# A change to a kernel

A Trainium2 kernel in Tile. Each change is traced through the code before it is run; then its result is given, and at the end why.

## The inputs

From the reference program:

~~~python
D_MODEL = 1024
BATCH = 1
SEQ = 256
DEPTH = 2
GRID_W = 64
CTX_LEN = 256
N_MIXERS = 2
NORM_EPS = 1e-6
RW_HEAD = 64
RW_HEADS = D_MODEL // RW_HEAD
DECAY_LORA = 64
AAA_LORA = 64
GATE_LORA = 128
LNX_EPS = 64e-5
DA_HEADS = 8
DA_HEAD = D_MODEL // (2 * DA_HEADS)
QBLOCK = 128
ROPE_BASE = 10000.0
ROPE_FREQS = DA_HEAD // 4
N_GROUPS = 4
EXPERTS_PER_GROUP = 8
TOP_K_IN_GROUP = 2
D_EXPERT = D_MODEL // 4
kernel_name = 'hybrid_rwkv7_diffattn_hmoe_prefix_dit'
~~~

The reference program's inputs, by name, type and shape:

~~~text
x: float32 [1, 256, 1024]
c: float32 [1, 1024]
ctx: float32 [1, 256, 1024]
c_ctx: float32 [1024]
norm1_g: float32 [2, 1024]
norm2_g: float32 [2, 1024]
w_mod: float32 [2, 1024, 6144]
b_mod: float32 [2, 6144]
rw_mu: float32 [1, 6, 1024]
rw_w_rkv: float32 [1, 3, 1024, 1024]
rw_w0: float32 [1, 2, 1024]
rw_w1: float32 [1, 2, 1024, 64]
rw_w2: float32 [1, 2, 64, 1024]
rw_a0: float32 [1, 2, 1024]
rw_a1: float32 [1, 2, 1024, 64]
rw_a2: float32 [1, 2, 64, 1024]
rw_g1: float32 [1, 1024, 128]
rw_g2: float32 [1, 128, 1024]
rw_k_k: float32 [1, 1024]
rw_k_a: float32 [1, 1024]
rw_r_k: float32 [1, 16, 64]
rw_lnx_g: float32 [1, 1024]
rw_lnx_b: float32 [1, 1024]
rw_w_o: float32 [1, 1024, 1024]
da_w_qkv: float32 [1, 1024, 3072]
da_q_norm_g: float32 [1, 64]
da_k_norm_g: float32 [1, 64]
da_lam_q1: float32 [1, 64]
da_lam_k1: float32 [1, 64]
da_lam_q2: float32 [1, 64]
da_lam_k2: float32 [1, 64]
da_subln_g: float32 [1, 128]
da_w_o: float32 [1, 1024, 1024]
moe_router_g: float32 [2, 1024, 4]
moe_router_g_b: float32 [2, 4]
moe_router_e: float32 [2, 4, 1024, 8]
moe_router_e_b: float32 [2, 4, 8]
moe_w_gate: float32 [2, 4, 8, 1024, 256]
moe_w_up: float32 [2, 4, 8, 1024, 256]
moe_w_down: float32 [2, 4, 8, 256, 1024]
~~~

## The kernel

This version passes the check below. Parts that the changes do not touch are left out, as marked.

~~~python
import math
from contextlib import ExitStack
import numpy as np
import concourse.bass as bass
import concourse.tile as tile
from concourse import mybir
F32 = mybir.dt.float32
F32R = mybir.dt.float32r
BF16 = mybir.dt.bfloat16
I32 = mybir.dt.int32
AF = mybir.ActivationFunctionType
OP = mybir.AluOpType
AX = mybir.AxisListType
PSUM = bass.MemoryType.PSUM
P = 128
D = 1024
KT = D // P
NC_ = 256
T = 512
CH = 64
NCH = T // CH
# ... lines 22 to 90 left out
def _rope():
# ... lines 92 to 99 left out
    for r in range(P):
        j = r % 64
        ax, hf, f = j // 32, (j % 32) // 16, j % 16
# ... lines 103 to 106 left out
STATIC = (2, 6)
CST = {}
SCAN_CST = ("mgk0", "mgk1", "qm", "eye", "smask")
def _consts():
# ... lines 111 to 142 left out
    for which in range(2):
        off = 0
        out = []
        for n, v in c.items():
# ... lines 147 to 151 left out
            out.append(v)
        parts.append(np.concatenate(out, 1))
    return parts
_consts()
AT_POS = dict(
    core=[16, 22, 29, 34, 34, 39],
    next=[4, 5, 11, 15, 18],
# ... lines 159 to 226 left out
c7 d7 c7 d7 c7 d7 y7 w c7 d7 c7 d7 y7 w c7 d7 c7 d7 y7 w y7*2 c7 w d7 c7*2 d7*2 y7 w c7 d7 c7 d7 y7 w c7 d7 c7 d7 y7
w c7 d7 c7 d7 c7 d7 y7 w c7 d7 c7 d7 y7 w c7 d7 c7 d7 y7 w y7*2 c7 w d7 c7 d7 y7 w c7 d7 c7 d7 y7 w c7*2 d7*2 y7*3 w
n7*3 w n7*2 w n7 w n7 w*2 n7 w*2 n7*2 w n7*2 w n7*2 w*2
"""
def scan_order():
    for w in SCAN.split():
        n, _, m = w.partition("*")
        for _ in range(int(m or 1)):
# ... lines 235 to 241 stand in the diff
        two = [([(0, 64), (1, 64)], 0), ([(6, 64), (7, 64)], 256)]
        four = [([(2 + i, 32) for i in range(4)], 128)] + [([(8 + 4 * j + i, 32) for i in range(4)], 384 + 128 * j)
                                                          for j in range(6)]
    else:
        big = [([(2 + i, 96), (30 + i, 32)], 128 + 128 * i) for i in range(2)]
        two = [([(0, 64), (1, 64)], 0)] + [([(4 + 2 * i, 64), (5 + 2 * i, 64)], 384 + 128 * i) for i in range(5)]
        four = [([(14 + 4 * j + i, 32) for i in range(4)], 1024 + 128 * j) for j in range(4)]
    kinds = dict(A=big, P=two, Q=four)
    return [kinds[c].pop(0) for c in ORDER[layer]]
def expert_loads(layer):
    return [(r, c) for es, _ in expert_units(layer) for c in range(3) for r, _ in es]
class Ring:
    def __init__(self):
        self.got, self.todo, self.pools = {}, [], []
    def third(self, dtype=F32):
        self.pools.append(self.pools.pop(0))
        pool, tag, bufs = self.pools[-1]
        return pool.tile([P, 2048], dtype, name="ring", tag=tag, bufs=bufs)
# ... lines 260 to 266 left out
class Prog:
# ... lines 268 to 275 left out
    def cst(self, n):
        i, o, w = CST[n]
        return (self.consts2 if i else self.consts)[:, o:o + w]
    def vec(self, n, p):
        return self.vecs[:, VEC[n] + p:VEC[n] + p + 1]
    def gemv_bank(self, *a, **k):
        for _ in self.gemv_steps(*a, **k):
            pass
    def gemv_steps(self, layer, b, wpool, pspool, spool, tags=(("gv_ps", 1), ("gv_pm", 1)), wb=2, cut=1,
# ... lines 285 to 295 left out
        for i, (k, u) in enumerate(steps):
            nxt = load(i + 1) if i + 1 < len(steps) else None
            for g in range(4):
                nc.tensor.matmul(ps[32 * g:32 * g + 32, u * n:(u + 1) * n], self.cst_c[:, k, :], w[:, g, :],
                                 start=(i == 0), stop=(k == 7), skip_group_check=True)
# ... lines 301 to 303 left out
        nc.scalar.copy(rows, ps)
        yield
        pm = pspool.tile([P, 4, 4, 2], F32, name="gv_pm", tag=tags[1][0], bufs=tags[1][1])
        for s in range(4):
            nc.tensor.matmul(pm[:, s].rearrange("p g r -> p (g r)"), rows[:, s * P:(s + 1) * P],
                             self.cst("sel"), start=True, stop=True)
# ... lines 310 to 379 left out
    def rwkv(self):
        tc, nc, A = self.tc, self.nc, self.A
        with ExitStack() as es:
# ... lines 383 to 400 left out
            xp = self.es.enter_context(tc.tile_pool(name="xp", bufs=1, side="right"))
# ... lines 402 to 404 left out
    def open_stream(self, pool):
        self.xp = pool
        self.X = [pool.tile([P, KT, NC_], F32, name=f"X{s}", tag=f"X{s}") for s in range(2)]
# ... lines 408 to 411 left out
    def rwkv_features(self):
# ... lines 413 to 415 left out
        with ExitStack() as es:
            fa = es.enter_context(tc.tile_pool(name="f_a", bufs=1))
            pp = es.enter_context(tc.tile_pool(name="f_ps", bufs=2, space=PSUM))
            xT = fa.tile([P, KT, T], F32, name="xT")
            nc.sync.dma_start(xT, A["xT"])
            ss = pp.tile([P, T], F32, name="ss", tag="ss", bufs=1)
# ... lines 422 to 424 left out
                nc.tensor.matmul(ss, self.cst("ones"), sq, start=(k == 0), stop=(k == 7))
# ... lines 426 to 479 left out
    def rwkv_scan_body(self):
# ... lines 481 to 483 left out
        ident = self.cst("ident")
        HS = (slice(0, 64), slice(64, 128))
        with ExitStack() as es:
            sb = es.enter_context(tc.tile_pool(name="s_sb", bufs=1))
            ps = es.enter_context(tc.tile_pool(name="s_ps", bufs=1, space=PSUM))
# ... lines 489 to 498 left out
            EP = sb.tile([P, 2, 2, NCH, CH + 1], F32, name="EP")
# ... lines 500 to 547 left out
            def feats(p, st, first=False):
# ... lines 549 to 556 left out
                at2 = sb.tile([P, 2, T], F32, name="at", tag="at", bufs=1)
# ... lines 558 to 566 left out
                def sides(z):
                    ep, em = EP[:, z, 0], EP[:, z, 1]
# ... lines 569 to 725 left out
                    t = ps.tile([P, 4, P], F32, name="tp", tag="g", bufs=3)
# ... lines 727 to 758 left out
            def solve(p, st):
# ... lines 760 to 765 left out
                X = sb.tile([P, T], F32, name="X", tag="X", bufs=1).rearrange("p (t c) -> p t c", c=16)
# ... lines 767 to 771 left out
                hf = (slice(0, 16), slice(16, 32))
# ... lines 773 to 810 left out
                tp = ps.tile([P, 16, 32], F32, name="tl", tag="sv", bufs=1)
# ... lines 812 to 829 left out
                xp = ps.tile([P, 2, NCH, 32], F32, name="xp", tag="sv", bufs=1)
# ... lines 831 to 882 left out
                py = st["py"] = ps.tile([P, T], F32, name="py", tag="py", bufs=1)
# ... lines 884 to 954 left out
                    o = ps.tile([P, T], F32, name="po", tag="mm", bufs=1)
# ... lines 956 to 990 left out
        for j, (s, _) in enumerate(segs):
# ... lines 992 to 997 left out
    def normed(self, layer, segs, TT, ss, lt, lp, pool, sc, tag, *rtag):
        nc, X, h2 = self.nc, self.X, self.h2
# ... lines 1000 to 1004 left out
            nc.tensor.transpose(lp[:, i, :], ls[:, i * P:(i + 1) * P], self.cst("ident")[0:36, 0:36])
# ... lines 1006 to 1021 left out
    def out_proj(self, zs, wname, layer, segs, gname, TT, load_res, ks=range(KT)):
        tc, nc, A, X = self.tc, self.nc, self.A, self.X
        m2 = self.modcols(layer, 2)
        with ExitStack() as es:
            es.enter_context(tc.manual_schedule(engines=ENGINES))
            wp = es.enter_context(tc.tile_pool(name="o_w", bufs=3))
            sp = es.enter_context(tc.tile_pool(name="o_s", bufs=2))
            pp = es.enter_context(tc.tile_pool(name="o_ps", bufs=2, space=PSUM))
# ... lines 1030 to 1039 left out
            ss = pp.tile([P, TT], F32, name="o_ss", bufs=1)
            lt = pp.tile([36, TT], F32, name="lt", bufs=1)
            lp = pp.tile([P, TT // P, 36], F32, name="lp", bufs=1)
            sqs = [None] * KT
            wf = None
            def sums(p):
                nc.tensor.matmul(ss, self.cst("ones"), sqs[p], start=(p == 0), stop=(p == 7))
            def logits(p):
                for j, (s, cs) in enumerate(segs):
                    nc.tensor.matmul(lt[:, cs], wf[:, j, p, :], X[s][:, p, :], start=(p + j == 0), stop=(p == 7),
                                     skip_group_check=True)
            for p in range(KT):
# ... lines 1052 to 1057 left out
                sqs[p] = sp.tile([P, TT], F32, name="o_sq", tag="sq", bufs=3)
# ... lines 1059 to 1070 left out
    def attention(self):
        tc, nc, A = self.tc, self.nc, self.A
        X = self.X
        ident = self.cst("ident")
        li = 0.8 - 0.6 * math.exp(-0.3)
        ring = self.ring
        segs = ((0, slice(0, NC_)), (1, slice(NC_, T)))
        lat = slice(NC_, T)
        with ExitStack() as es:
# ... lines 1080 to 1082 left out
            with ExitStack() as es2:
                es2.enter_context(tc.manual_schedule(engines=ENGINES))
                pp = es2.enter_context(tc.tile_pool(name="a_ps", bufs=1, space=PSUM))
                sp = es2.enter_context(tc.tile_pool(name="a_s", bufs=1))
# ... lines 1087 to 1101 left out
                    nc.tensor.matmul(lp, self.cst("ones")[0:64, :], pr, start=True, stop=True)
# ... lines 1103 to 1218 left out
                def norm_o(h, f):
                    if h < 0:
                        return
                    so = st[h]["so"]
# ... lines 1223 to 1226 left out
                def core(h):
# ... lines 1228 to 1232 left out
                    def scores(qt):
                        s = d["s"] = pp.tile([P, 2, T], F32, name="scp", tag="sc")
                        for m in range(2):
                            ms = slice(64 * m, 64 * m + 64)
# ... lines 1237 to 1252 left out
                    def flip(qt):
                        tp = pp.tile([P, 4, P], F32, name="atp", tag="atp")
                        for kt in range(4):
                            nc.tensor.transpose(tp[:, kt, :], es[qt, 0][:, kt * P:(kt + 1) * P], ident)
                        nc.scalar.copy(AT[:, qt], tp)
# ... lines 1258 to 1272 left out
                    av = pp.tile([P, 2, P], F32, name="av", tag="av")
                    ot = sp.tile([P, 2, P], F32, name="ot", tag="ot", bufs=2)
                    so = d["so"] = sp.tile([P, 2], F32, name="so", tag="so", bufs=2)
# ... lines 1276 to 1280 left out
                    for qt in range(2):
                        nc.scalar.activation(ot[:, qt, :], av[:, qt, :], AF.Copy, scale=rz[:, qt, 0:1])
                        o2 = sp.tile([P, P], F32, name="o2", tag="o2")
                        nc.scalar.activation(o2, ot[:, qt, :], AF.Square, accum_out=so[:, qt:qt + 1])
                    yield
                    for qt in range(2):
                        nc.vector.tensor_scalar(ot[:, qt, :], ot[:, qt, :], so[:, qt:qt + 1], None, op0=OP.mult)
                    yield
                    zp = pp.tile([P, 2, P], F32, name="zp", tag="av")
                    for qt in range(2):
                        nc.tensor.transpose(zp[:, qt, :], ot[:, qt, :], ident)
                    z = sp.tile([P, NC_], F32, name="z", tag="z")
                    nc.scalar.activation(z, zp.rearrange("p a t -> p (a t)"), AF.Copy, scale=sg)
                    nc.scalar.copy(ZH[:, h, :], z)
                    nc.vector.tensor_tensor(ZL[:, h, :], z, ZH[:, h, :].bitcast(F32), OP.subtract)
                    yield
                def at(*gens):
                    for i in range(40):
                        for g, pos in gens:
                            for _ in range(pos.count(i)):
                                next(g, None)
# ... lines 1302 to 1311 left out
                def out_steps():
                    for hs in (range(5), (5,), (6,), (7,)):
                        for c, h in ((c, h) for c in range(4) for h in hs):
                            if h == 0:
                                ops[c] = pp.tile([P, 2, NC_], F32, name="o_prj", tag=("prj", "prj", "sw", "ss")[c],
                                                 bufs=(2, 2, 1, 1)[c])
                            for i in range(2):
                                os = slice(i * 1024 + h * P, i * 1024 + h * P + P)
                                w = (whi[12 + c][:, os], wlo[12 + c][:, os])
                                for n, (x, y) in enumerate(((0, 0), (0, 1), (1, 0))):
                                    nc.tensor.matmul(ops[c][:, i, :], w[x], (ZH[:, h, :], ZL[:, h, :])[y],
                                                     start=(h + i + n == 0), stop=(h == 7 and n == 2),
                                                     skip_group_check=True)
                            yield
                rs = self.rs3
                sg3 = [split(c, q) for q in range(4) for c in range(3)]
                def parts(n):
                    for _ in range(n):
                        for _ in sg3.pop(0):
                            pass
                parts(3)
# ... lines 1333 to 1338 stand in the diff
                    rows_b(k)
                    if k < 6:
                        rows_a(k + 2)
                    rows_c(k)
                    if k < 6:
                        parts(1 + k % 2)
                    if k == 0:
                        smalls()
                    if k == 6:
                        lam()
                    for _, f in ways:
                        f(k)
                ZH = self.xp.tile([P, KT, NC_], F32R, name="ZH", tag="X0")
                for which in (1, 0):
                    drawn(0, which, ways[1 - which][0])
                for i in range(2):
                    nc.vector.tensor_copy(V1s[0][:, i, :], ways[2 + i][0])
                cores = [core(h) for h in range(8)]
                AP = AT_POS
                for h in range(7):
                    c = cores[h]
                    gens = [(c, AP["core"])]
                    if h > 0:
                        gens.insert(0, (cores[h - 1], AP["next"]))
                    gens.append((turned(h), AP["turned"]))
                    g = h // 2
                    if h % 2 == 0:
                        gens.append((vals(g, 2), AP["val"]))
                        if h < 6:
                            gens.append((splits([3 * g + 3]), AP["splitk"]))
                            gens.append((splits([3 * g + 4]), AP["splitv"]))
                        else:
                            gens.append((splits([1], "o"), AP["splitv"]))
                    else:
                        gens.append((vals(g + 1, 0), AP["val"]))
                        gens.append((splits([3 * g + 5]), AP["splitk"]))
                        if h == 5:
                            gens.append((splits([0], "o"), AP["splitv"]))
                    gens.append((proj(h + 1), AP["proj"]))
                    at(*gens)
                op = out_steps()
                at((cores[6], AP["next7"]), (turned(7), AP["turned7"]),
# ... lines 1381 to 1387 left out
                ss = pp.tile([P, NC_], F32, name="o_ss", tag="atp")
                rt = pp.tile([P, 2, T], F32, name="rt", tag="sc")
# ... lines 1390 to 1393 left out
                for c in range(4):
                    next(op)
                    for p in (2 * c, 2 * c + 1):
                        x = X[1][:, p, :]
# ... lines 1398 to 1401 left out
                        nc.tensor.matmul(ss, self.cst("ones"), sq, start=(p == 0), stop=(p == 7))
                        nc.tensor.matmul(lt, wf[:, 0, p, :], x, start=(p == 0), stop=(p == 7))
                ring.more(8)
                H2 = self.xp.tile([P, KT, NC_], F32, name="H2", tag="H0")
                self.h2 = lambda k: H2[:, k, :]
                self.normed(1, segs, NC_, ss, lt, rt[:, 1, 0:72].rearrange("p (i e) -> p i e", e=36), sp, sc,
                            ("sq", 2), "n4", "q_rs")
    def open_ring(self):
        tc, nc, A = self.tc, self.nc, self.A
        pool = self.es.enter_context(tc.tile_pool(name="ring", bufs=8, side="right"))
# ... lines 1412 to 1418 left out
        for j, n in enumerate(("tri", "ones")):
            nc.gpsimd.tensor_copy(self.trR[:, j], self.cst(n))
# ... lines 1421 to 1423 left out
        ring = self.ring = Ring()
        ring.pools = [(pool, "ring", 8)] * 8
# ... lines 1426 to 1428 left out
        def experts(layer, n=32):
            return [(load, (layer, r, c), A["wexp"][layer, r, :, c * 2048:(c + 1) * 2048])
                    for r, c in expert_loads(layer) if r < n]
        ring.todo = experts(0, STATIC[0]) + ["further"]
        for g in range(4):
            for i, c in enumerate((4 + g, 8 + g, g)):
                ring.todo.append((load, ("q", 3 * g + i), A["wqkv"][c]))
                if 3 * g + i == 3:
                    ring.todo.append(None)
# ... lines 1438 to 1441 left out
    def moe(self, layer, TT):
        tc, nc, A = self.tc, self.nc, self.A
        NT = TT // P
        shapes = expert_units(layer)
        C0, cap = P * len(shapes), 128
        X, h2 = self.X, self.h2
        ident = self.cst("ident")
        ring = self.ring
        third, more = ring.third, ring.more
        wrt, brt = self.wrt[:, layer], self.brt[:, layer]
        with ExitStack() as es:
            mp = es.enter_context(tc.tile_pool(name=f"m{layer}", bufs=1))
            pp = es.enter_context(tc.tile_pool(name=f"m{layer}p", bufs=1, space=PSUM))
            rp_ = es.enter_context(tc.tile_pool(name=f"m{layer}r", bufs=1))
            xp = es.enter_context(tc.tile_pool(name=f"m{layer}x", bufs=1))
            manual = tc.manual_schedule(engines=ENGINES)
            manual.__enter__()
            def st(name, *shape):
                return rp_.tile([P] + list(shape), F32, name=name)
            def bc(t, n):
                return t[:, :, None].to_broadcast([P, NT, n])
            if layer == 0:
                HI, LO = (mp.tile([P, NT, 4, 256], F32R, name=n) for n in ("HI", "LO"))
            else:
# ... lines 1466 to 1477 stand in the diff
                tp = tp.rearrange("p (a c) -> p a c", a=2)
                nc.scalar.copy(HI[:, i, o], tp)
                lows.append(lambda: nc.vector.tensor_tensor(LO[:, i, o], tp, HI[:, i, o].bitcast(F32), OP.subtract))
            def low(n):
                for _ in range(n):
                    lows.pop(0)()
# ... lines 1484 to 1490 stand in the diff
            for n, (i, hf) in enumerate(early[:7]):
                if n in (0, NT):
                    warm(rp[:, 0:4].rearrange("p a b -> p (a b)"), WARM[layer][n > 0])
                rows(i, hf)
            warm(rp[:, 0:4].rearrange("p a b -> p (a b)"), WARM[layer][2])
            lg = self.lg[:, 0:NT]
            def first_max(vals, mx, rc, n, name):
                eq = st(name + "q", NT, n)
                nc.vector.tensor_tensor(eq, vals, bc(mx, n), OP.is_ge)
                nc.vector.tensor_tensor(eq, eq, self.cst(rc)[:, None, :].to_broadcast([P, NT, n]), OP.mult)
                m = st(name + "m", NT)
                nc.vector.tensor_reduce(m, eq, AX.X, OP.max)
# ... lines 1503 to 1507 left out
            nc.vector.tensor_reduce(gm, gl, AX.X, OP.max)
            ohg = first_max(gl, gm, "r4", 4, "c")
            te = st("te", NT, 4, 8)
            nc.vector.tensor_tensor(te, lg[:, :, 4:36].rearrange("p n (g e) -> p n g e", e=8),
                                    ohg[:, :, :, None].to_broadcast([P, NT, 4, 8]), OP.mult)
            el = st("el", NT, 8)
            nc.vector.tensor_reduce(el, te.rearrange("p n g e -> p n e g"), AX.X, OP.add)
            m1 = st("m1", NT)
            nc.vector.tensor_reduce(m1, el, AX.X, OP.max)
# ... lines 1517 to 1520 left out
            nc.vector.tensor_reduce(m2, el2, AX.X, OP.max)
            oh2 = first_max(el2, m2, "r8", 8, "b")
            Ms = []
            for j, oh in enumerate((oh1, oh2)):
                m = st(f"M{j}", NT, 4, 8)
                nc.vector.tensor_tensor(m, ohg[:, :, :, None].to_broadcast([P, NT, 4, 8]),
                                        oh[:, :, None, :].to_broadcast([P, NT, 4, 8]), OP.mult)
                Ms.append(m.rearrange("p n g e -> p n (g e)"))
            M = rp_.tile([P, NT, 32], F32R, name="M")
            nc.vector.tensor_tensor(M, Ms[0], Ms[1], OP.add)
# ... lines 1531 to 1537 left out
            for i, hf in early[7:]:
                rows(i, hf)
# ... lines 1540 to 1542 left out
            rank = st("rank", NT, 32)
            nc.scalar.copy(rank, rp)
            cnt = st("cntr", 32)
            nc.scalar.copy(cnt, cn)
            def by_count():
                nonlocal rkp, base, erow, ids
                bcs = xp.tile([P, 3, 32], F32, name="bcs", tag="at", bufs=1)
                key, own, perm = (bcs[:, i] for i in range(3))
                nc.vector.scalar_tensor_tensor(key, cnt, 32.0, brt[:, 36:68], op0=OP.mult, op1=OP.add)
                cmp = xp.tile([P, 32, 32], F32, name="cmp", tag="OB", bufs=1)
                nc.vector.tensor_tensor(cmp, key[:, None, :].to_broadcast([P, 32, 32]),
                                        key[:, :, None].to_broadcast([P, 32, 32]), OP.is_gt)
                pos = st("pos", 32)
                nc.vector.tensor_reduce(pos, cmp, AX.X, OP.add)
                nc.vector.tensor_tensor(own[0:32], pos[0:32], ident[0:32, 0:32], OP.mult)
                poc = st("poc", 1)
                nc.vector.tensor_reduce(poc[0:32], own[0:32], AX.X, OP.add)
                nc.vector.tensor_scalar(perm[0:32], self.cst("iota")[0:32, 0:32], poc[0:32], None, op0=OP.is_equal)
                rt = pp.tile([32, TT], F32, name="rt", tag="y", bufs=3)
                for i in range(NT):
                    nc.tensor.transpose(rt[:, i * P:(i + 1) * P], rk[:, i, :], ident)
                rts = xp.tile([32, TT], F32, name="rts", tag="OT", bufs=2)
                nc.scalar.copy(rts, rt)
                yield
                pr = pp.tile([P, NT, 32], F32, name="pr", tag="y", bufs=3)
                ip = pp.tile([1, 32], F32, name="ip", tag="y", bufs=3)
                nc.tensor.matmul(ip, self.cst("pidx")[0:32], perm[0:32], start=True, stop=True)
                ids = rp_.tile([1, 32], I32, name="ids")
# ... lines 1571 to 1574 left out
                nc.scalar.copy(rkp, pr)
# ... lines 1576 to 1580 left out
                base = st("base", 32)
                def steps(to, *terms):
                    for (s_, f), prev in zip(terms, [None] + [to] * len(terms)):
                        if prev is None:
                            nc.vector.tensor_scalar(to, s_, f[0], f[1], op0=OP.mult, op1=OP.add)
                        else:
                            nc.vector.scalar_tensor_tensor(to, s_, f, prev, op0=OP.mult, op1=OP.add)
                at_ = (2, 4, 14, 30) if layer == 0 else (2, 6, 8)
                sst = xp.tile([P, 4, 32], F32, name="sst", tag="OT", bufs=2)
                ss_ = [sst[:, i, :] for i in range(len(at_))]
                for t, n in zip(ss_, at_):
                    nc.vector.tensor_scalar(t, pos, float(n), 32.0, op0=OP.is_ge, op1=OP.mult)
                slope = own
                if layer == 0:
# ... lines 1595 to 1597 left out
                    steps(base, (s2, (-3.0, -64.0)), (s4, 7.0), (s14, 13.0), (s30, -131.0))
                else:
# ... lines 1600 to 1602 left out
                    steps(base, (s2, (1.0, -64.0)), (s6, -5.0), (s8, 7.0))
                nc.vector.tensor_tensor(slope, slope, pos, OP.mult)
                nc.vector.tensor_tensor(base, base, slope, OP.add)
                nc.vector.tensor_tensor(cnt, cnt, shift, OP.add)
                nc.vector.tensor_tensor(rank, rank, shift[:, None, :].to_broadcast([P, NT, 32]), OP.add)
            OHs, XGs, gps = {}, {}, [None]
            def onehots(n):
                g, h = divmod(n + 1, 2)
                if h == 0 or n == 0:
                    OHs[g] = xp.tile([P, NT, 256], F32R, name="OH", tag="OH", bufs=2)
                    XGs[g] = xp.tile([P, KT, 256], F32, name="XG", tag="XG", bufs=2)
                es_ = shapes[n][0]
                of = rkp if es_[0][0] >= STATIC[layer] else rk
                parts = [es_] if es_[0][1] == es_[-1][1] else [es_[:1], es_[1:]]
                at = h * P
                for part in parts:
                    (r0, w), nj = part[0], len(part)
                    o = OHs[g][:, :, at:at + nj * w].rearrange("p n (e c) -> p n e c", c=w)
                    at += nj * w
                    for i in range(NT):
                        nc.vector.tensor_tensor(o[:, i], self.cst("iota")[:, None, 0:w].to_broadcast([P, nj, w]),
                                                of[:, i, r0:r0 + nj, None].to_broadcast([P, nj, w]), OP.is_equal)
            def gather(g, k):
                if k % 2 == 0:
                    gps[0] = pp.tile([P, 2, 256], F32, name="gp", tag="ht" if g == 0 and k % 4 else "xg", bufs=1)
                    if g + k == 0:
                        warm(gps[0][:, 0, 0:P], WARM[layer][3])
                gp = gps[0]
                c = slice(0 if g else P, 256 if 2 * g < len(shapes) else P)
                n = 0
                for i in range(NT):
                    for h in (HI, LO):
                        nc.tensor.matmul(gp[:, k % 2, c], h[:, i, k // 2, k % 2 * P:k % 2 * P + P], OHs[g][:, i, c], start=(n == 0),
                                         stop=(n == 2 * NT - 1))
                        n += 1
                if k % 2:
                    nc.scalar.copy(XGs[g][:, k - 1:k + 1, c], gp[:, :, c])
            class Unit:
                pass
            def unit(n):
                u = Unit()
                u.n, u.po = n, {}
                es_, u.base = shapes[n]
                u.ne, u.w_ = len(es_), min(w for _, w in es_)
                of = [r for r, w in es_ for _ in range(w // u.w_)]
                u.nj = len(of)
                u.PW = slice(0, P)
                u.w = lambda j, c: ring.got[layer, of[j], c]
                XG, h = XGs[(n + 1) // 2], (n + 1) % 2 * P
                u.xg = lambda k, j: XG[:, k, h + j * u.w_:h + (j + 1) * u.w_]
                return u
            def up(u, k):
                if k == 0:
                    u.pg = pp.tile([P, 512], F32, name="pg", tag="gu", bufs=1)
                for j in range(u.nj):
                    nc.tensor.matmul(u.pg[u.w_ * j:u.w_ * (j + 1), :], u.xg(k, j), u.w(j, k // 4)[:, k % 4 * 512:k % 4 * 512 + 512],
                                     start=(k == 0), stop=(k == 7))
            def act(u):
                PW = u.PW
                u.hs = xp.tile([P, 256], F32, name="hs", tag="hs", bufs=2)
                nc.scalar.activation(u.hs[PW], u.pg[PW, 0:256], AF.Silu)
                nc.vector.tensor_tensor(u.hs[PW], u.hs[PW], u.pg[PW, 256:512], OP.mult)
            def turn(u):
                PW = u.PW
                ht = pp.tile([P, 2, P], F32, name="ht", tag="ht", bufs=1)
                for f in range(2):
                    nc.tensor.transpose(ht[:, f, PW], u.hs[PW, f * P:(f + 1) * P], ident[PW, PW])
# ... lines 1670 to 1678 stand in the diff
                    for j in range(u.nj):
                        js = slice(u.w_ * j, u.w_ * (j + 1))
                        nc.tensor.matmul(u.po[n][js, :], u.HT[:, f, js], u.w(j, 2)[:, f * 1024 + n * 512:f * 1024 + n * 512 + 512], start=(f == 0),
                                         stop=(f == 1))
                PW = u.PW
                nc.scalar.activation(u.OB[PW, 0, n, :], u.po[n][PW, :], AF.Copy, scale=u.gate[PW])
                nc.vector.scalar_tensor_tensor(u.OB[PW, 1, n, :], u.po[n][PW, :], u.gate[PW],
                                               u.OB[PW, 0, n, :].bitcast(F32), op0=OP.mult, op1=OP.subtract)
            def places(u):
                sid = xp.tile([P, 1], F32, name="sid", tag="sid", bufs=2)
                nc.vector.tensor_scalar(sid, self.cst("pidx"), u.base if u.n is None else float(u.base), None, op0=OP.add)
                gs = xp.tile([P, 2], F32, name="gs", tag="gs", bufs=2)
                OT = xp.tile([P, TT], F32R, name="OT", tag="OT", bufs=2)
                for j in range(2):
                    at = xp.tile([P, TT], F32, name="at", tag="at", bufs=1)
                    nc.vector.scalar_tensor_tensor(at, SB[:, j, :], sid, WB[:, j, :], op0=OP.is_equal,
                                                   op1=OP.mult, accum_out=gs[:, j:j + 1])
                u.gate = xp.tile([P, 1], F32, name="gate", tag="gate", bufs=2)
                nc.vector.tensor_tensor(u.gate, gs[:, 0:1], gs[:, 1:2], OP.add)
                nc.vector.tensor_scalar(OT, SB[:, 0, :], sid, None, op0=OP.is_equal)
                nc.vector.scalar_tensor_tensor(OT, SB[:, 1, :], sid, OT.bitcast(F32), op0=OP.is_equal, op1=OP.add)
                u.OT = OT
            m5 = self.modcols(layer, 5)
            segs = ((0, slice(0, NC_)), (1, slice(NC_, 2 * NC_))) if TT == T else ((1, slice(0, NC_)),)
            def join(k, y):
                for s, cs in segs:
                    nc.vector.scalar_tensor_tensor(X[s][:, k, :], y[:, cs], m5[:, k, s:s + 1], X[s][:, k, :],
                                                   op0=OP.mult, op1=OP.add)
            def scatter(k, *us):
                yp = pp.tile([P, TT], F32, name="yp", tag="y", bufs=3)
                for i, (u, h) in enumerate((u, h) for u in us for h in range(2)):
# ... lines 1710 to 1715 left out
                elif n == 0:
# ... lines 1717 to 1721 left out
            def rest_of_router():
                nonlocal SB, WB, erow, nun, cb, sos
# ... lines 1724 to 1727 left out
                nc.vector.tensor_tensor(e2, m2, m1, OP.subtract)
                nc.scalar.activation(e2, e2, AF.Exp)
                gz = st("gz", NT)
                nc.vector.tensor_reduce(gz, ge, AX.X, OP.add)
                dn = st("dn", NT)
                nc.vector.tensor_scalar(dn, e2, 1.0, None, op0=OP.add)
                nc.vector.tensor_tensor(dn, dn, gz, OP.mult)
                w12 = st("w12", 2, NT)
# ... lines 1736 to 1752 stand in the diff
                nc.vector.scalar_tensor_tensor(one, PI.rearrange("p e i -> p (e i)"), pid1,
# ... lines 1754 to 1799 stand in the diff
                u.w = lambda j, c: ws[c]
                u.ws = ws
                XG = xp.tile([P, KT, n], F32, name="XGU", tag="XG", bufs=2)
                u.xg = lambda k, j: XG[:, k, :]
                def pick():
                    oh = []
                    for j in range(2):
                        d = xp.tile([P, NT], F32, name="ud", tag="ud", bufs=2)
                        nc.vector.tensor_scalar(d, sos[j], base, None, op0=OP.subtract)
                        o = xp.tile([P, NT, n], F32, name="uo", tag="hs", bufs=2)
                        nc.vector.tensor_tensor(o, self.cst("iota")[:, None, 0:n].to_broadcast([P, NT, n]),
                                                d[:, :, None].to_broadcast([P, NT, n]), OP.is_equal)
                        oh.append(o)
                    uh = xp.tile([P, NT, n], F32R, name="uh", tag="OH", bufs=2)
                    nc.vector.tensor_tensor(uh, oh[0], oh[1], OP.add)
                    for k in range(KT):
                        gp = pp.tile([P, n], F32, name="gpu", tag="xg", bufs=1)
# ... lines 1817 to 1822 left out
                        nc.scalar.copy(XG[:, k, :], gp)
# ... lines 1824 to 1834 left out
            N = len(shapes)
            onehots(0)
            low(len(lows))
            bn = by_count()
            rr = rest_of_router()
            last = None
            for s in range(N):
                cur = unit(s) if s else None
                if s == 0:
# ... lines 1844 to 1851 stand in the diff
                        more(cur.ne)
                    if s == 0 and k == 0:
# ... lines 1854 to 1877 stand in the diff
                    side = [lambda k=k: gather(g, k) for k in range(h * 4, h * 4 + 4)] if 2 * g - 1 < N else []
                    for k in range(KT):
                        scatter(k, last)
                        if k in (0, 1, 4, 5) and side:
                            side.pop(0)()
                        if k == 3:
                            turn(cur)
# ... lines 1885 to 1888 left out
            def squares():
                sqs = []
                ss = pp.tile([P, TT], F32, name="ss3", tag="xg", bufs=1)
                for k in range(KT):
                    if k % 4 == 0:
                        sq4 = xp.tile([P, 4, TT], F32, name="sq4", tag="XG", bufs=2)
                    sqs.append(sq4[:, k % 4, :])
# ... lines 1896 to 1903 stand in the diff
            next(sqg, None)
            for k in range(KT):
                scatter(k, last)
                next(sqg, None)
                if layer == 1:
                    nc.sync.dma_start(self.out[:, k, :], X[1][:, k, :])
            manual.__exit__(None, None, None)
            nc.vector.memset(cb, float(C0))
            ecur = rp_.tile([1, P], I32, name="ecur")
            esh = rp_.tile([1, P], I32, name="esh")
# ... lines 1914 to 1919 stand in the diff
                    fetch(reg, c, u.ws, c)
                u.pick()
                for k in range(KT):
                    up(u, k)
                act(u)
                turn(u)
                places(u)
# ... lines 1927 to 1930 left out
                if layer == 1:
                    nc.sync.dma_start(self.out, X[1])
                else:
                    for _ in squares():
# ... lines 1935 to 1938 left out
def kernel(**inputs):
# ... lines 1940 to 1943 left out
    A = {n: nc.dram_tensor("in_" + n, a.shape, mybir.dt.from_np(a.dtype), kind="ExternalInput").ap()
# ... lines 1945 to 1951 left out
~~~

## The check

Each version is built for the chip and then run in the instruction-level simulator with its race detector on. The run must end, and the outputs must be finite and agree with the reference within bounds. A version can fail by a data race, a semaphore race, a deadlock, NaN or inf, wrong values, a read of memory that it has not written, or a refusal by the build. The simulator fills memory that was never written with NaN and refuses most reads of bytes that still belong to an earlier tile. Tile gives a tile its slot at its first write; tiles of one tag take their slots in the order in which the code first writes them, while other ready work may be reordered; a deadlock over slots is found when the kernel is built. The race detector takes semaphore waits and drains, with what follows from them, as order. Queue order serves between TensorE's matmuls and transposes, except in the row-tile case below; on another engine it does not order a compute instruction's write after an earlier compute instruction's read, whatever the distance. It also counts as data races, when nothing orders them, two engines on one PSUM bank and 32-partition quadrant, reads included; two matmuls from different row tiles of one tiling mode into one bank and quadrant; and two Pool instructions in which different Q7 cores both read or both write the same 16 partitions, the cores being counted from each operand's start partition. A wait on an engine's compute instruction covers its earlier compute instructions. Most reads of SBUF or PSUM bytes last written under another tensor's name are refused, padding included.

## Change 1, to the kernel above

~~~diff
--- before.py
+++ after.py
@@ -235,7 +235,7 @@
             yield n
 ORDER = ("PAPQPQPQAPQP", "PQQQQQQQP")
 AHEAD = 1
-WARM = ([4, 4, 12, 10], [4, 8, 12, 6])
+WARM = ([4, 4, 0, 8], [4, 8, 2, 3])
 def expert_units(layer):
     if layer == 1:
         big = []
@@ -1333,6 +1333,9 @@
                 self.rstd(rs, rs, D, T, 0, into=True)
                 V1s[0] = sp.tile([P, 4, 2 * P], F32, name="V1", tag="V1", bufs=2)
                 ways = [product(0, 1), product(0, 0), value(0, 0, "sw", 1), value(0, 1, "atp", 1)]
+                for _ in range(24):
+                    nc.tensor.matmul(ways[0][0][:, 0:P], self.cst("ones"), self.cst("ones"), start=True, stop=True,
+                                     skip_group_check=True)
                 rows_a(0)
                 rows_a(1)
                 for k in range(KT):
@@ -1466,12 +1469,7 @@
                 HI, LO = (self.xp.tile([P, NT, 4, 256], F32R, name=n, tag=t) for n, t in (("HI", "X0"), ("LO", "H1")))
             def rows(i, hf):
                 tag = ("gu", "y", "xg", "ht", "po", "po", "y", "gu")[hf * NT + i]
-                if tag != "po":
-                    tp = pp.tile([P, 512], F32, name="htp", tag=tag, bufs=3 if tag == "y" else 1)
-                else:
-                    if not pos_:
-                        pos_.append(pp.tile([P, 2, 512], F32, name="htp", tag="po", bufs=1))
-                    tp = pos_[0][:, (hf * NT + i) % 2, :]
+                tp = pp.tile([P, 512], F32, name="htp", tag=tag, bufs={"y": 3, "po": 2}.get(tag, 1))
                 for k in range(4):
                     nc.tensor.transpose(tp[:, k * P:(k + 1) * P], h2(hf * 4 + k)[:, i * P:(i + 1) * P], ident)
                 o = slice(hf * 2, hf * 2 + 2)
@@ -1484,7 +1482,7 @@
             def warm(ps, n):
                 for _ in range(n):
                     nc.tensor.matmul(ps, self.cst("ones"), self.cst("ones"), start=True, stop=True, skip_group_check=True)
-            lows, pos_ = [], []
+            lows = []
             trR = self.trR
             early = [(i, hf) for hf in range(2) for i in range(NT)]
             rp = pp.tile([P, 5, 32], F32, name="rp", tag="y", bufs=3)
@@ -1670,9 +1668,7 @@
                 u.HT = xp.tile([P, 2, P], F32, name="HT", tag="HT", bufs=1)
                 nc.scalar.copy(u.HT[:, :, PW], ht[:, :, PW])
             def down(u, n):
-                if n == 0:
-                    po = pp.tile([P, 2, 512], F32, name="po", tag="po", bufs=1)
-                    u.po = [po[:, i, :] for i in range(2)]
+                u.po[n] = pp.tile([P, 512], F32, name="po", tag="po", bufs=2)
                 if n == 0:
                     u.OB = xp.tile([P, 2, 2, 512], F32R, name="OB", tag="OB", bufs=1)
                 for f in range(2):
@@ -1736,17 +1732,38 @@
                 nc.vector.reciprocal(w12[:, 0, :], dn)
                 nc.vector.tensor_tensor(w12[:, 1, :], w12[:, 0, :], e2, OP.mult)
                 yield
+                own = base
+                sl = st("sl", NT, 32)
+                nc.vector.tensor_tensor(sl, rank, own[:, None, :].to_broadcast([P, NT, 32]), OP.add)
+                ov = xp.tile([P, NT, 32], F32, name="ov", tag="at", bufs=1)
+                nc.vector.tensor_scalar(ov, rank, float(cap), 65536.0, op0=OP.is_ge, op1=OP.mult)
+                nc.vector.tensor_tensor(ov, ov, sl, OP.add)
+                own_s = []
+                for j in range(2):
+                    t = st(f"ms{j}", NT, 32)
+                    nc.vector.tensor_tensor(t, Ms[j], ov, OP.mult)
+                    so = st(f"so{j}", NT)
+                    nc.vector.tensor_reduce(so, t, AX.X, OP.add)
+                    own_s.append(so)
+                yield
+                SB = rp_.tile([P, 2, TT], F32, name="SB")
+                WB = rp_.tile([P, 2, TT], F32, name="WB")
+                for to, j, of in ((SB, 0, own_s[0]), (SB, 1, own_s[1]), (WB, 0, w12[:, 0, :]), (WB, 1, w12[:, 1, :])):
+                    spread(to, j, of)
+                    yield
                 NI = 8 if layer == 0 else 4
-                B = xp.tile([P, 32, NI], F32, name="B", tag="hs", bufs=2)
+                B = st("B", 32, NI)
                 thr = self.cst("thr")[:, cap // 64 - 1:cap // 64 - 1 + NI]
                 nc.vector.tensor_tensor(B, cnt[:, :, None].to_broadcast([P, 32, NI]),
                                         thr[:, None, :].to_broadcast([P, 32, NI]), OP.is_gt)
-                one = xp.tile([P, 32 * NI], F32, name="one", tag="hs", bufs=2)
+                one = st("one", 32 * NI)
                 nc.vector.memset(one, 1.0)
+                yield
                 PI = st("PI", 32, NI)
                 nc.vector.tensor_tensor_scan(PI.rearrange("p e i -> p (e i)"), one, B.rearrange("p e i -> p (e i)"), 0.0,
                                              OP.mult, OP.add)
                 nc.vector.tensor_tensor(B, B, self.cst("iota")[:, 0:32][:, :, None].to_broadcast([P, 32, NI]), OP.mult)
+                yield
                 pid1 = st("pid1", 1)
                 nc.vector.tensor_scalar(pid1, self.cst("pidx"), 1.0, None, op0=OP.add)
                 EUc = st("EUc", 1)
@@ -1754,46 +1771,43 @@
                                                B.rearrange("p e i -> p (e i)"), op0=OP.is_equal, op1=OP.mult)
                 nc.vector.tensor_reduce(EUc, one, AX.X, OP.add)
                 yield
-                ep = pp.tile([1, P], F32, name="ep", tag="y", bufs=3)
-                nc.tensor.matmul(ep, EUc, ident, start=True, stop=True)
-                own = base
                 DO = st("DO", 32, NI)
                 nc.vector.tensor_tensor(DO[:, :, 1:], PI[:, :, 1:], PI[:, :, 0:NI - 1], OP.subtract)
                 nc.vector.tensor_scalar(DO[:, :, 1:], DO[:, :, 1:], 64.0, -64.0, op0=OP.mult, op1=OP.add)
                 nc.vector.tensor_scalar(DO[:, :, 0], PI[:, :, 0], 64.0, float(C0 - cap - 64), op0=OP.mult, op1=OP.add)
                 nc.vector.tensor_tensor(DO[:, :, 0], DO[:, :, 0], own, OP.subtract)
-                sl = st("sl", NT, 32)
-                nc.vector.tensor_tensor(sl, rank, own[:, None, :].to_broadcast([P, NT, 32]), OP.add)
-                ov = xp.tile([P, NT, 32], F32, name="ov", tag="at", bufs=1)
+                yield
+                ov = st("ov2", NT, 32)
                 for i in range(1, NI + 1):
                     nc.vector.scalar_tensor_tensor(ov, rank, float(cap + 64 * (i - 1)),
                                                    DO[:, None, :, i - 1].to_broadcast([P, NT, 32]), op0=OP.is_ge, op1=OP.mult)
                     nc.vector.tensor_tensor(sl, sl, ov, OP.add)
+                    if i % 2 == 0:
+                        yield
                 sos = []
-                t = ov
                 for j in range(2):
-                    nc.vector.tensor_tensor(t, Ms[j], sl, OP.mult)
-                    so = st(f"so{j}", NT)
-                    nc.vector.tensor_reduce(so, t, AX.X, OP.add)
+                    nc.vector.tensor_tensor(ov, Ms[j], sl, OP.mult)
+                    so = st(f"sf{j}", NT)
+                    nc.vector.tensor_reduce(so, ov, AX.X, OP.add)
                     sos.append(so)
                 yield
+                ep = pp.tile([1, P], F32, name="ep", tag="y", bufs=3)
+                nc.tensor.matmul(ep, EUc, ident, start=True, stop=True)
                 erow = rp_.tile([1, P], I32, name="erow")
                 nc.vector.tensor_copy(erow, ep)
                 nun = rp_.tile([1, 1], I32, name="nun")
                 nc.vector.tensor_copy(nun, PI[0:1, 31, NI - 1:NI])
                 cb = st("cb", 1)
-                SB = rp_.tile([P, 2, TT], F32, name="SB")
-                WB = rp_.tile([P, 2, TT], F32, name="WB")
-                for to, j, of in ((SB, 0, sos[0]), (SB, 1, sos[1]), (WB, 0, w12[:, 0, :]), (WB, 1, w12[:, 1, :])):
-                    bp = pp.tile([P, TT], F32, name="bp", tag="y", bufs=3)
-                    for i in range(NT):
-                        nc.tensor.transpose(bp[:, i * P:(i + 1) * P], of[:, i:i + 1].to_broadcast([P, P]), ident)
-                    nc.scalar.copy(to[:, j, :], bp)
-                    yield
+                yield
+            def spread(to, j, of):
+                bp = pp.tile([P, TT], F32, name="bp", tag="y", bufs=3)
+                for i in range(NT):
+                    nc.tensor.transpose(bp[:, i * P:(i + 1) * P], of[:, i:i + 1].to_broadcast([P, P]), ident)
+                nc.scalar.copy(to[:, j, :], bp)
             SB = WB = sos = erow = nun = cb = rkp = base = ids = None
             def beyond(base):
                 u = Unit()
-                u.nj, u.n, u.base, u.w_ = 1, None, base, 64
+                u.nj, u.n, u.base, u.w_, u.po = 1, None, base, 64, {}
                 n = 64
                 u.PW = slice(0, n)
                 ws = {}
@@ -1844,8 +1858,9 @@
                     next(bn, None)
                     for k in range(KT):
                         gather(0, k)
+                        if k == (5 if layer == 0 else 6):
+                            next(bn, None)
                     cur = unit(0)
-                    next(bn, None)
                 for k in range(KT):
                     up(cur, k)
                     if k % 4 == 3:
@@ -1854,24 +1869,25 @@
                         next(bn, None)
                         onehots(1)
                         onehots(2)
-                    elif s == 0 and k in (2, 3, 5):
+                    elif s == 0 and k in (2, 3):
                         next(rr)
+                    elif s > 1 and k in (3, 6):
+                        next(rr, None)
                     elif s and k == 1:
                         places(cur)
-                    elif s % 2 and k == 4:
+                    if s % 2 and k == 4:
                         for n in (s + 2, s + 3):
                             if n < N:
                                 onehots(n)
                 act(cur)
                 if s == 0:
-                    side = [lambda k=k: gather(1, k) for k in range(KT)]
-                    for k, f in enumerate(side):
-                        f()
-                        if k in (1, 2, 3, 4):
+                    for k in range(KT):
+                        if k < 4:
                             next(rr)
-                        if k == 4:
+                        if k == 3:
                             places(cur)
-                        if k == 2:
+                        gather(1, k)
+                        if k == 3:
                             turn(cur)
                 else:
                     g, h = divmod(s + 3, 2)
@@ -1896,8 +1912,10 @@
                     yield
                     for s, cs in segs:
                         nc.scalar.activation(sqs[k][:, cs], X[s][:, k, :], AF.Square)
-                    for i in [k - 3] * (k > 2) + [5, 6, 7] * (k == 7):
-                        nc.tensor.matmul(ss, self.cst("ones"), sqs[i], start=(i == 0), stop=(i == 7))
+                    if k > 0:
+                        nc.gpsimd.tensor_tensor(sqs[0], sqs[0], sqs[k], OP.add)
+                warm(ss[:, 0:P], 6)
+                nc.tensor.matmul(ss, self.cst("ones"), sqs[0], start=True, stop=True)
                 nc.scalar.copy(self.rs3, ss)
                 yield
             sqg = squares() if layer == 0 else iter(())
@@ -1914,6 +1932,8 @@
             nc.vector.tensor_copy(ecur, erow)
             nv = nc.values_load(nun[0:1, 0:1], min_val=0, max_val=24)
             with tc.For_i(0, nv, 1):
+                for j in range(2):
+                    spread(SB, j, sos[j])
                 u = beyond(cb)
                 reg = nc.sync.value_load(ecur[0:1, 0:1], min_val=0, max_val=31)
                 for c in range(3):
~~~

### Trace

1. The diff, in order.
   - `WARM` changes its warm-up counts; one is now 0.
   - Attention adds 24 matmuls into `ways[0][0][:, 0:P]`.
   - `rows` takes tag `po` as `[P, 512]`, bufs 2, and `pos_` goes.
   - `down` takes one `po` tile per `n`.
   - `rest_of_router` is reordered. `B`, `one`, `ov2`, `ms*` and `sf*` become or are new `st` tiles. `SB` comes from `own_s`, `spread` is factored out, and `ep` moves late.
   - `beyond` gains `u.po = {}`.
   - The second `next(bn)` moves into the gather loop.
   - The `next(rr)` calls are re-placed, and `turn` and `places` shift.
   - `squares` sums on GpSimd into `sqs[0]`, then does 6 warm matmuls and one real one.
   - The overflow loop rewrites `SB` from `sos`.

2. WARM. Does the zero leave `rp` unwritten? Layer 0 is `[4, 4, 0, 8]`, so `n == 0` still issues 4 matmuls into `rp[:, 0:4]`. The zero only drops the later filler. `WARM[layer][3]` writes `gps[0][:, 0, 0:P]`, while gather 0 uses `c = slice(128, 256)` with its own `start=(n == 0)`. The filler's columns are not copied out. Closed.

3. Attention filler. The operands are `cst("ones")`, 128x128 fp32, and the output is 128 columns of the PSUM object that `product(0, 1)` returns. Do leftover sums reach the product? The `product` body is left out. An accumulation whose first matmul starts the group clears the written bits of the whole bank on the 32-partition quadrants its output touches, as the Trainium skill's PSUM page states, so the filler is overwritten. The filler uses all 128 rows and comes first on TensorE. `for _, f in ways: f(k)` keeps all four ways live through k = 7, so earlier first writing of `ways[0]` takes a slot it was going to hold anyway. The tile's exact shape is not printed; `ways[2 + i][0]` being copied as a 2-D block suggests a 2-D tile.

4. PSUM in `moe`. Tags are gu 1, y 3, xg 1, ht 1. `po` was one 4096-byte tile (2 banks) and is now 2 tiles of 2048 bytes (2 banks). The total is 8 banks. In layer 0, `rows` indices 4 and 5 take `po`. Their deferred `LO` reads are flushed by `low(len(lows))` before any `down`. Layer 1 has NT = 2, so indices 0 to 3 are gu, y, xg, ht. `down(u, 0)` and `down(u, 1)` each fill one bank; the ACT read and then the DVE read (which needs OB part 0) are dependent, so the two engines do not meet on that bank. `unit` sets `u.po` to `{}`, and `beyond` now does too.

5. Does `next(rr)` without a default run out? Yields: 1 after `w12`, 2 after `own_s`, 3 to 6 after the spreads, 7 after `one`, 8 after `B`, 9 after `EUc`, 10 after `DO`. The loop then gives 4 for NI = 8 (11 to 14), `sos` is 15 and the last is 16. Layer 1 (NI = 4) gives 14 in all. Calls at s = 0: k = 2 and 3, then k = 0 to 3 of the second loop, so 6. These reach exactly yield 6. Old count: 3 + 4 = 7 calls against 7 printed yields, so the hidden start holds none. For s > 1: layer 0 has s = 2..11, 20 calls for 10 needed; layer 1 has s = 2..8, 14 calls for 8. `erow`, `nun`, `cb` and `sos` exist before the overflow code.

6. Are `SB` and `WB` written before `places`? Second loop: k = 0 gives SB0, k = 1 SB1, k = 2 WB0, k = 3 WB1, and only then `places(cur)`. Yes. For s >= 2, `k == 1` is not in (3, 6), so the elif still reaches `places`. The `s % 2 and k == 4` test is now a plain `if`, and still fires.

7. Values in `SB`. `ov = 65536` where `rank >= 128`, plus `sl = rank + base`. The shifted rank makes 128 the common threshold: pos 0 in layer 0 has base -64 and is shifted. An overflowing token gets a value above 65000, exact in fp32, and no static `sid` equals it. A non-overflowing token gets `rank + base`, the same number as `sl` untouched by the loop's `is_ge`. Static units therefore match the former result.

8. Overflow units. `places(u)` there needs final slots. Each trip runs `spread(SB, j, sos[j])` for j = 0 and 1 first, where `sos` comes from `sl` after all NI steps. Trip 0, a middle trip and the last write the same values. The writes against the previous trip's reads are ordered by the back edge of `tc.For_i`, which is a full barrier by default. `WB` is unchanged. `bp` cycles in the three y slots. `spread` is defined before the generator first runs. Sound.

9. Slots. Does `ov` in tag `at` (bufs 1) block `places`? Its last read is the j = 1 multiply before yield 2, while `places` comes after yield 6. The long-lived copy is `ov2` in `rp_`, and `B` and `one` leave tag `hs`, so `act` cannot wait on them across yields. `ep` takes a y slot and is read by `tensor_copy(erow, ep)` in the same resume. `bcs`, also in `at`, ends with `slope` in the third `bn` call at k = 0, before rr's second call at k = 3.

10. `bn` moved. The second call after gather k = 5 (or 6) allocates `pr` and `ip` in y; gather holds xg or ht. At k = 6 a half-filled `gp` in ht is untouched. `onehots(1)` comes after the third call, so `rkp` and `base` exist.

11. `turn` after gather(1, 3): gather 1 uses only xg and `turn` uses ht, whose last gather-0 user was copied at k = 7. `act` precedes it.

12. `squares`. GpSimd adds fp32 SBUF tiles, with no PSUM operand. `sqs[0]` is read and written in place. Every add starts at partition 0, so each Q7 core touches its own 16 partitions, as the skill's GPSIMD page describes. ACT-to-Pool and Pool-to-PE orders are Tile waits. The first `sq4` now lives to the end and the second takes the other XG slot; two slots suffice for k = 0..7. The 6 fillers write `ss[:, 0:P]`, then `start=True, stop=True` overwrites all 512 columns. The sum over partitions of the sum over k equals the former one. The ninth `next(sqg)` completes k = 7 and the copy to `rs3`.

13. Space. In layer 0 `rp_` grows by 1024 + 1024 + 512 + 512 + 512 plus two 16-byte tiles before padding, about 3.6 KiB. The pool total cannot be formed from the printed lines. Names such as `B`, `one`, `ms0` and `sf0` meet no printed twin.

14. Weighing. No printed line yields a fault. The riskiest new access is the overflow `places` reading an `SB` built for static units, closed by `spread(SB, j, sos[j])` at the head of each trip. The remainder is unseen space and the unseen shape from `product`. The forecast is a pass.

Verdict before the run: it passes the check (chance of passing: 80 in 100).

### Result

The version passed the check. It also gave the right result on a Trainium2 chip.

## Why change 1 passed

A near version deadlocked:

~~~text
DeadlockException: Deadlock detected!
Tile hs_8228 (needed by I-8229, InstActivation from kernel.py::1661) is waiting for a slot of tag 'hs' (without tag= or offset=, a tile's tag is its name) of pool 'm0x' (bufs=2); all of that tag's slots are held by B_8209, one_8211.
Tile yp_8261 (needed by I-8262, InstMatmult from kernel.py::1707) is waiting for a slot of tag 'y' of pool 'm0p' (bufs=3); all of that tag's slots are held by yp_8231, yp_8244, yp_8257.
[cut]
~~~

From that version to this one:

~~~diff
--- before.py
+++ after.py
@@ -1753,9 +1753,9 @@
                     yield
                 NI = 8 if layer == 0 else 4
-                B = xp.tile([P, 32, NI], F32, name="B", tag="hs", bufs=2)
+                B = st("B", 32, NI)
                 thr = self.cst("thr")[:, cap // 64 - 1:cap // 64 - 1 + NI]
                 nc.vector.tensor_tensor(B, cnt[:, :, None].to_broadcast([P, 32, NI]),
                                         thr[:, None, :].to_broadcast([P, 32, NI]), OP.is_gt)
-                one = xp.tile([P, 32 * NI], F32, name="one", tag="hs", bufs=2)
+                one = st("one", 32 * NI)
                 nc.vector.memset(one, 1.0)
                 yield
@@ -1778,5 +1778,5 @@
                 nc.vector.tensor_tensor(DO[:, :, 0], DO[:, :, 0], own, OP.subtract)
                 yield
-                ov = xp.tile([P, NT, 32], F32, name="ov", tag="at", bufs=1)
+                ov = st("ov2", NT, 32)
                 for i in range(1, NI + 1):
                     nc.vector.scalar_tensor_tensor(ov, rank, float(cap + 64 * (i - 1)),
~~~

The easiest break is a tile of a shared tag kept alive across a `yield`. `rest_of_router` now spreads its work over units: after six calls at s = 0, calls come at k = 3 and k = 6 of each unit from s = 2. Call 7 (s = 2, k = 3) writes `B` and `one`. Call 9 (s = 3, k = 3) still reads both for `EUc`. Between them stands `act(cur)` of unit 2, which needs an `hs` slot. In the near version both `hs` slots belonged to these tiles. The message says so: `hs_8228` waits while all slots "are held by B_8209, one_8211". The `yp` line likely follows from that stall.

`B = st("B", 32, NI)` and `one = st("one", 32 * NI)` give each its own tag in `rp_`. The kernel before the change kept them in `hs` safely, because creation and last read lay between two yields.

`ov2` closes the same gap for tag `at` (bufs 1): its tile lives from call 11 (s = 4) to call 15 (s = 6) in layer 0, or call 13 (s = 5) in layer 1, across `places` of s = 5. The version with only that line left in `at` was not run. The rule, that a slot is freed only after its tile's last access, comes from the message and the code.

The trace in hindsight. The forecast was right. Step 9 decided it: it closed the `hs` wait with `B` and `one` leaving that tag, and named `ov2` for `at`. Steps 5 and 6 supply the call counts behind it (16 and 14 yields, places after six calls), and these recount correctly.

Step 13 is false in "about 3.6 KiB": 1024 + 1024 + 3 × 512 + 32 is 3616 bytes, about 3.5 KiB.

Step 14 named the overflow `SB` as the riskiest access, closed by `spread(SB, j, sos[j])`. That closure holds, but the near version failed over slots instead.

Step 3 rested on the unprinted `product`, and step 13 on a total that cannot be formed. The result settles both: the filler built and ran, and the pools fit.

To carry over. When straight-line code in a generator is cut by new `yield`s, list every tile live across each one. Check that nothing run between the calls needs the last slot of its tag before the tile's final read, where that read waits behind it through the fixed engine order or a dependency.
